# A change to a kernel

A Trainium2 kernel in Tile for eight cores. Each change is traced through the code before it is run; then its result is given, and at the end why.

## The inputs

From the reference program:

~~~python
D_MODEL = 1024
BATCH = 1
SEQ = 2048
DEPTH = 1
CHUNK = 64
Q_BLOCK = 128
EPS = 1e-6
D_MIX = D_MODEL
M_HEADS = 4
M_WIDTH = D_MIX // 2
M_HEAD_DIM = M_WIDTH // M_HEADS
CONV_WIDTH = 4
A_HEADS = 4
A_WIDTH = D_MIX - M_WIDTH
A_HEAD_DIM = A_WIDTH // A_HEADS
A_QK_DIM = A_HEAD_DIM // 2
IN_SIZES = (2 * M_WIDTH, M_WIDTH, M_WIDTH, M_HEADS, M_HEADS, A_WIDTH, A_WIDTH, A_WIDTH)
IN_COLS = sum(IN_SIZES)
IN_SPLITS = tuple(int(s) for s in np.cumsum(IN_SIZES)[:-1])
N_GROUPS = 4
EXPERTS_PER_GROUP = 8
N_EXPERTS = N_GROUPS * EXPERTS_PER_GROUP
TOP_K = 2
D_EXPERT = D_MODEL // 2
MOE_BLOCK = 256
kernel_name = 'hymba_mlstm_diffattn_hmoe_block'
_drawn_inputs = setup_float32
def setup_float32(seed: int = 0) -> dict:
    key = jax.random.key(0)
    ks = jax.random.split(key, 24)
    nrm = jax.random.normal
    f32 = jnp.float32
    L = DEPTH
    gain = lambda k, n: 1.0 + 0.01 * nrm(k, (L, n), f32)
    return {
        'x': nrm(ks[0], (BATCH, SEQ, D_MODEL), f32),
        'norm1_w': gain(ks[1], D_MODEL),
        'w_in': nrm(ks[2], (L, D_MODEL, IN_COLS), f32) * D_MODEL ** -0.5,
        'b_igate': 0.1 * nrm(ks[3], (L, M_HEADS), f32),
        'b_fgate': jnp.linspace(3.0, 6.0, M_HEADS, dtype=f32)[None, :] + 0.1 * nrm(ks[4], (L, M_HEADS), f32),
        'conv_w': nrm(ks[5], (L, CONV_WIDTH, 2 * M_WIDTH), f32) * CONV_WIDTH ** -0.5,
        'conv_b': 0.01 * nrm(ks[6], (L, 2 * M_WIDTH), f32),
        'm_norm_w': gain(ks[7], M_HEAD_DIM),
        'q_norm_w': gain(ks[8], A_QK_DIM),
        'k_norm_w': gain(ks[9], A_QK_DIM),
        'lambda_q1': 0.1 * nrm(ks[10], (L, A_QK_DIM), f32),
        'lambda_k1': 0.1 * nrm(ks[11], (L, A_QK_DIM), f32),
        'lambda_q2': 0.1 * nrm(ks[12], (L, A_QK_DIM), f32),
        'lambda_k2': 0.1 * nrm(ks[13], (L, A_QK_DIM), f32),
        'a_norm_w': gain(ks[14], A_HEAD_DIM),
        'w_out': nrm(ks[15], (L, D_MIX, D_MODEL), f32) * D_MIX ** -0.5,
        'norm2_w': gain(ks[16], D_MODEL),
        'w_group': nrm(ks[17], (L, D_MODEL, N_GROUPS), f32) * D_MODEL ** -0.5,
        'b_group': 0.01 * nrm(ks[18], (L, N_GROUPS), f32),
        'w_expert': nrm(ks[19], (L, D_MODEL, N_EXPERTS), f32) * D_MODEL ** -0.5,
        'b_expert': 0.01 * nrm(ks[20], (L, N_EXPERTS), f32),
        'w_gate': nrm(ks[21], (L, N_EXPERTS, D_MODEL, D_EXPERT), f32) * D_MODEL ** -0.5,
        'w_up': nrm(ks[22], (L, N_EXPERTS, D_MODEL, D_EXPERT), f32) * D_MODEL ** -0.5,
        'w_down': nrm(ks[23], (L, N_EXPERTS, D_EXPERT, D_MODEL), f32) * D_EXPERT ** -0.5,
    }
def setup_float32(seed=0):
    import zlib
    import numpy as np
    out = dict(_drawn_inputs(seed))
    spreads = {}
    factors = {'b_igate': 64.0,
     'conv_b': 4.506,
     'm_norm_w': 3.869,
     'q_norm_w': 5.106,
     'k_norm_w': 4.231,
     'lambda_q1': 5.857,
     'a_norm_w': 4.498,
     'norm2_w': 3.208,
     'b_group': 5.835,
     'b_expert': 4.807}
    for name, (base, spread) in spreads.items():
        noise = np.random.default_rng([zlib.crc32(name.encode()), seed]).standard_normal(out[name].shape)
        drawn = base * np.exp(spread * noise) if base else spread * noise
        out[name] = __import__('jax').numpy.asarray(drawn.astype(out[name].dtype))
    for name, factor in factors.items():
        out[name] = (out[name] * factor).astype(out[name].dtype)
    return out
def setup_inputs():
    return {k: jnp.asarray(v).astype(jnp.bfloat16) for k, v in setup_float32(0).items()}
~~~

## The kernel

This version passes the check below. Parts that the changes do not touch are left out, as marked.

~~~python
import math
from contextlib import ExitStack
import concourse.bass as bass
from concourse import mybir
A = mybir.AluOpType
AF = mybir.ActivationFunctionType
AX = mybir.AxisListType
F32 = mybir.dt.float32
BF = mybir.dt.bfloat16
F16 = mybir.dt.float16
I32 = mybir.dt.int32
U32 = mybir.dt.uint32
GROUPS = [list(range(8))]
DBG = False
EPS = 1e-6
CAP = 128
XC = 64
NEG = -30000.0
def input_shard_spec():
    return {}
def kernel(tc, ins, outs):
    nc = tc.nc
    V, S, G, T = nc.vector, nc.scalar, nc.gpsimd, nc.tensor
# ... lines 24 to 27 left out
    def dump(name, ap, shape, dt=F32):
        if DBG:
            d = nc.dram_tensor("dbg_" + name, list(shape), dt, kind="Internal")
            dma(out=d[tuple(slice(None) for _ in shape)], in_=ap)
    xall = [nc.dram_tensor(f"xall{a}", [1024, 1024], BF, kind="Internal") for a in range(2)]
    pc = [nc.dram_tensor(f"pc{a}", [1024, 1024], BF, kind="Internal") for a in range(2)]
    es = ExitStack()
    with es:
        per = es.enter_context(tc.sbuf_pool(name="per", bufs=1))
        ps = es.enter_context(tc.psum_pool(name="ps", bufs=2))
        sm = es.enter_context(tc.sbuf_pool(name="sm", bufs=2))
        def pst(tag, shape, dt=F32):
            return ps.tile(shape, dt, name="ps_" + tag, tag=tag)
        identf = per.tile([128, 128], F32, name="identf")
        G.memset(identf[:], 0.0)
        G.affine_select(out=identf[:], in_=identf[:], compare_op=A.not_equal, fill=1.0, base=0, pattern=[[-1, 128]], channel_multiplier=1)
        identb = per.tile([128, 128], BF, name="identb")
        V.tensor_copy(identb[:], identf[:])
        identh = per.tile([128, 128], F16, name="identh")
        V.tensor_copy(identh[:], identf[:])
        onesf = per.tile([128, 128], F32, name="onesf")
        V.memset(onesf[:], 1.0)
        onesh = per.tile([128, 128], F16, name="onesh")
        V.memset(onesh[:], 1.0)
        us = per.tile([128, 128], F32, name="us")
        G.affine_select(out=us[:], in_=onesf[:], compare_op=A.is_gt, fill=0.0, base=0, pattern=[[1, 128]], channel_multiplier=-1)
        cmask = per.tile([128, 4, 128], BF, name="cmask")
        G.memset(cmask[:], 0.0)
        G.affine_select(out=cmask[:], in_=cmask[:], compare_op=A.is_ge, fill=NEG, base=0, pattern=[[0, 4], [1, 128]], channel_multiplier=-1)
        mrow = per.tile([1, 2, 128], F16, name="mrow")
# ... lines 58 to 60 left out
        mhalf = per.tile([128, 16], F32, name="mhalf")
        V.memset(mhalf[:], -0.5)
        iota8 = per.tile([128, 8], F32, name="iota8")
        G.iota(iota8[:], pattern=[[1, 8]], base=0, channel_multiplier=0, allow_small_or_imprecise_dtypes=True)
        zer16 = per.tile([128, 128], F32, name="zer16")
        V.memset(zer16[:], 0.0)
        pidf = per.tile([128, 1], F32, name="pidf")
        V.tensor_copy(pidf[:], iota8[:, bass.ds(pid, 1)])
        i88 = per.tile([128, 4], F32, name="i88")
        V.tensor_scalar(out=i88[:], in0=iota8[:, 0:4], scalar1=8.0, scalar2=None, op0=A.mult)
        pg4 = per.tile([128, 4], F32, name="pg4")
        V.tensor_scalar(out=pg4[:], in0=i88[:], scalar1=pidf[:], scalar2=None, op0=A.add)
        usm1 = per.tile([128, 128], F16, name="usm1")
        V.tensor_scalar(out=usm1[:], in0=us[:], scalar1=-1.0, scalar2=None, op0=A.add)
        def rsqrt_into(outt, x, scale, eps, n):
            t = sm.tile([128, 16], F32, name="rst", tag="rst")
            V.tensor_scalar(out=t[:, 0:n], in0=x, scalar1=scale, scalar2=eps, op0=A.mult, op1=A.add)
            G.tensor_tensor(out=outt, in0=t[:, 0:n], in1=mhalf[:, 0:n], op=A.pow)
        def run(*gens):
            for g in gens:
                for _ in g:
                    pass
        def step(g, n=1):
            for _ in range(n):
                next(g, None)
        ENG = {mybir.EngineType.PE, mybir.EngineType.DVE, mybir.EngineType.Activation, mybir.EngineType.Pool}
# ... lines 87 to 91 left out
        oh16 = pB.tile([16, 16, 128], F16, name="oh16")
# ... lines 93 to 95 left out
        def load_x(i):
            t = pb2.tile([128, 1024], BF, name="xin", tag="xin", bufs=6)
            dma(out=t[:], in_=x[i * 128:(i + 1) * 128, :])
            xts.append(t)
        load_x(0)
        vr = per.tile([28, 128], BF, name="vr")
        dma(out=vr[0:8, :], in_=ins["norm1_w"][0].rearrange("(k p) -> k p", p=128))
        wv = ins["w_in"][0].rearrange("(k p) n -> p k n", p=128)
        wA = pP.tile([128, 8, 386], BF, name="wA")
        wG = pP.tile([128, 8, 8], BF, name="wG")
        wB = pP.tile([128, 8, 256], BF, name="wB")
# ... lines 107 to 116 left out
        bqk = pP.tile([128, 2, 64], BF, name="bqk")
# ... lines 118 to 128 left out
        bgt = per.tile([128, 2, 4], BF, name="bgt")
        dma(out=bgt[:, 0, :], in_=ins["b_igate"][0].partition_broadcast(128))
        dma(out=bgt[:, 1, :], in_=ins["b_fgate"][0].partition_broadcast(128))
        lamv = pP.tile([128, 4, 64], BF, name="lamv")
        for k, nme in enumerate(["lambda_q1", "lambda_k1", "lambda_q2", "lambda_k2"]):
            dma(out=lamv[:, k, :], in_=ins[nme][0].partition_broadcast(128))
        brb = per.tile([128, 36], BF, name="brb")
        dma(out=brb[:, 0:4], in_=ins["b_group"][0].partition_broadcast(128))
        dma(out=brb[:, 4:36], in_=ins["b_expert"][0].partition_broadcast(128))
        w2b = per.tile([128, 1024], BF, name="w2b")
        dma(out=w2b[:], in_=ins["norm2_w"][0].partition_broadcast(128))
        wrb = per.tile([128, 8, 36], BF, name="wrb")
        dma(out=wrb[:, :, 0:4], in_=ins["w_group"][0].rearrange("(k p) n -> p k n", p=128))
        dma(out=wrb[:, :, 4:36], in_=ins["w_expert"][0].rearrange("(k p) n -> p k n", p=128))
        xo = per.tile([128, 2, 1024], BF, name="xo")
        for a in range(2):
            dma(out=xo[:, a, :], in_=x[bass.ds(pid * 128 + a * 1024, 128), :])
        eg, eu, ed = {}, {}, {}
        def load_expert(pool, g, which="gu", gate=False):
            for nme, key, dct in (("g", "w_gate", eg), ("u", "w_up", eu)):
                if nme in which:
                    t = pool.tile([128, 8, 512], BF, name=f"e{nme}{g}")
                    if gate:
                        G.tensor_copy(t[0:1, 0, 0:1], rcv[1][0:1, 0, 0:1])
                    dma(out=t[:], in_=ins[key][0][bass.ds(pid + 8 * g, 1)].rearrange("e (k p) f -> p (e k) f", p=128))
                    dct[g] = t
        def load_down(pool, g):
            td = pool.tile([128, 4, 1024], BF, name=f"ed{g}")
            dma(out=td[:], in_=ins["w_down"][0][bass.ds(pid + 8 * g, 1)].rearrange("e (k p) f -> p (e k) f", p=128))
            ed[g] = td
        x1 = [per.tile([128, 1024], F32, name=f"x1{a}") for a in range(2)]
        zt = x1[0][:, 0:512].bitcast(BF)
        V.memset(x1[0][:, 0:512], 0.0)
        vc = per.tile([128, 28], F32, name="vc")
# ... lines 163 to 165 left out
        w1s = per.tile([128, 8], F32, name="w1s")
        V.tensor_scalar(out=w1s[:], in0=vc[:, 0:8], scalar1=32.0, scalar2=None, op0=A.mult)
        cw = per.tile([128, 10], F32, name="cw")
        wan = per.tile([128, 1], F32, name="wan")
        wqk = pP.tile([128, 64], F32, name="wqk")
        lp = pP.tile([128, 2, 64], F32, name="lp")
        lsum = per.tile([128, 2], F32, name="lsum")
        lexp = per.tile([128, 2], F32, name="lexp")
        neglam = per.tile([128, 1], F32, name="neglam")
        gb = per.tile([128, 2], F32, name="gb")
        brt = per.tile([128, 36], F32, name="brt")
        wr = per.tile([128, 8, 36], F32, name="wr")
# ... lines 178 to 193 left out
        oh8 = pP.tile([8, 4, 128], F16, name="oh8")
        oh8s = pP.tile([8, 4], F32, name="oh8s")
        V.tensor_reduce(out=oh8s[:], in_=identf[0:8, 0:8].rearrange("p (j h) -> p j h", h=2), axis=AX.X, op=A.add)
        V.tensor_copy(oh8[:], oh8s[:].unsqueeze(2).to_broadcast([8, 4, 128]))
        ss = pB.tile([128, 16], F32, name="ss")
        rs = pB.tile([128, 16], F32, name="rs")
        vx = pB.tile([128, 16, 129], F16, name="vx")
        mm = pB.tile([128, 16, 2, 65], F16, name="mm")
        gt = pB.tile([128, 16, 2], F32, name="gt")
        pre = [pP.tile([128, 3 + 2048], F16, name=f"pre{s}") for s in range(2)]
        qkT = [pB.tile([128, 2048], F16, name=f"qkT{s}") for s in range(2)]
        xT, QK, KB, QB, SD, rbs, qks, t4s = [], [], [], [], [], {}, {}, {}
        whi = pP.tile([128, 8, 386], F16, name="whi")
        wlo = pP.tile([128, 8, 130], F16, name="wlo")
        wB16 = pP.tile([128, 8, 256], F16, name="wB16")
        def stage_x(g):
            xTg = pb2.tile([128, 8, 512], BF, name="xT", tag="xT")
            xT.append(xTg)
            for j in range(4):
# ... lines 213 to 217 left out
                junk = pb2.tile([128, 1024], BF, name="junk", tag="junk")
                S.activation(out=junk[:], in_=xts[i][:], func=AF.Square, accum_out=ss[:, i:i + 1])
            t4 = pb2.tile([128, 4], F32, name="t4", tag="t4", bufs=3)
# ... lines 221 to 223 left out
            rhl = pb2.tile([128, 4, 2], F16, name="rhl", tag="rhl")
# ... lines 225 to 227 left out
        def stage_proj(g):
            xTg = xT[g]
            qk = pb2.tile([128, 4, 130], F32, name="qk", tag="qk")
# ... lines 231 to 245 left out
        def stage_qk(g):
            qk = qks[g]
            qv = qk[:, :, 0:128].rearrange("p j (c f) -> p j c f", c=2)
            sq = pb2.tile([128, 4, 2, 64], F32, name="sq", tag="sq", bufs=1)
            S.activation(out=sq[:], in_=qv, func=AF.Square)
            s8 = pb2.tile([128, 8], F32, name="s8", tag="s8")
            V.tensor_reduce(out=s8[:], in_=sq[:].rearrange("p j c f -> p (j c) f"), axis=AX.X, op=A.add)
            e4 = pb2.tile([128, 4], F32, name="e4", tag="e4")
            V.tensor_scalar(out=e4[:], in0=t4s[g][:], scalar1=64 * EPS, scalar2=None, op0=A.mult)
            V.tensor_tensor(out=s8[:].rearrange("p (j c) -> p j c", c=2), in0=s8[:].rearrange("p (j c) -> p j c", c=2), in1=e4[:].unsqueeze(2).to_broadcast([128, 4, 2]), op=A.add)
            rn = pb2.tile([128, 8], F32, name="rn", tag="rn")
            G.tensor_tensor(out=rn[:], in0=s8[:], in1=mhalf[:, 0:8], op=A.pow)
            rnv = rn[:].rearrange("p (j c) -> p j c", c=2)
            qn = pb2.tile([128, 4, 2, 64], F32, name="qn", tag="qn")
            V.tensor_tensor(out=qn[:], in0=qv, in1=rnv.unsqueeze(3).to_broadcast([128, 4, 2, 64]), op=A.mult)
            qw = pb2.tile([128, 4, 64], F32, name="qw", tag="qw")
            G.tensor_tensor(out=qw[:], in0=qn[:, :, 0, :], in1=wqk[:].unsqueeze(1).to_broadcast([128, 4, 64]), op=A.mult)
            SA = pb2.tile([128, 4, 2, 64], F16, name="SA", tag="SA")
            SB = pb2.tile([128, 4, 2, 64], F16, name="SB", tag="SB")
            SC = pb2.tile([128, 4, 65], F16, name="SC", tag="SC")
            SDg = pB.tile([128, 4, 65], F16, name=f"SD{g}")
# ... lines 267 to 273 left out
            QKg = pB.tile([128, 2, 512], F16, name=f"QK{g}")
            KBg = pB.tile([65, 512], F16, name=f"KB{g}")
# ... lines 276 to 286 left out
        def stage_mqk(g):
# ... lines 288 to 290 left out
            rrow = pb2.tile([8, 128], F16, name="rrow", tag="rrow")
# ... lines 292 to 295 left out
            rb = pb2.tile([128, 512], F32, name="rb", tag="rb")
            S.copy(rb[:], prb[:].rearrange("p a b -> p (a b)"))
            for s in range(2):
# ... lines 299 to 304 left out
                y = pb2.tile([128, 512], F32, name="y", tag="y")
# ... lines 306 to 308 left out
                th = pb2.tile([128, 512], F32, name="th", tag="th")
                S.activation(out=th[:], in_=y[:], func=AF.Tanh)
                V.scalar_tensor_tensor(out=qkT[s][:, o:o + 512], in0=th[:], scalar=1.0, in1=y[:], op0=A.add, op1=A.mult)
        snd = [per.tile([128, 8, 192], F16, name=f"snd{a}") for a in range(2)]
        rcv = [per.tile([128, 8, 192], F16, name="rcv")] * 2
        QBs = {}
        def attn_max(g, tag="mm"):
            nmx = pB.tile([128, 4, 4], F32, name="nmx", tag="nmx", bufs=2)
# ... lines 317 to 329 left out
            QBg = pB.tile([65, 512], F16, name="QB", tag="QB", bufs=3)
# ... lines 331 to 333 left out
        def attn(g, lo=0, hi=99):
# ... lines 335 to 341 left out
            def scores(kt):
                kg, kj = divmod(kt, 4)
                q0 = kj * 128 if kg == g else 0
                w = 512 - q0
                pS = pst("s", [128, 512])
                sc[kt] = (pS, q0, w)
                T.matmul(pS[:, 0:w], lhsT=QK[kg][:, 1, kj * 128:(kj + 1) * 128], rhs=QK[g][:, 0, q0:512], start=True, stop=False)
                T.matmul(pS[:, 0:w], lhsT=KB[kg][:, kj * 128:(kj + 1) * 128], rhs=QBg[:, q0:512], start=False, stop=True)
            for kt in range(lo, min(lo + 2, last)):
                scores(kt)
            for kt in range(lo, last):
                kg = kt // 4
                pS, q0, w = sc[kt]
                pT = pB.tile([128, 512], F16, name="pT", tag="pT", bufs=3)
# ... lines 356 to 365 left out
            rl = pB.tile([128, 4], F32, name="rl", tag="rl", bufs=2)
# ... lines 367 to 397 left out
        gif = pB.tile([128, 2, 16], F32, name="gif")
        for k in range(2):
            V.tensor_scalar(out=gif[:, k, :], in0=gt[:, :, k], scalar1=gb[:, k:k + 1], scalar2=None, op0=A.add)
        fab = pB.tile([128, 16], F32, name="fab")
        V.scalar_tensor_tensor(out=fab[:], in0=gif[:, 1, :], scalar=-1.0, in1=gif[:, 1, :], op0=A.mult, op1=A.min)
        fe = pB.tile([128, 16], F32, name="fe")
        S.activation(out=fe[:], in_=fab[:], func=AF.Exp)
        fl = pB.tile([128, 16], F32, name="fl")
        S.activation(out=fl[:], in_=fe[:], func=AF.Ln, bias=1.0)
        V.scalar_tensor_tensor(out=gif[:, 1, :], in0=gif[:, 1, :], scalar=0.0, in1=fl[:], op0=A.min, op1=A.subtract)
# ... lines 408 to 410 left out
        gr = pB.tile([16, 2, 128], F32, name="gr")
        V.tensor_copy(gr[:], pg[:])
        R3 = pB.tile([16, 3, 128], F32, name="R3")
        bi = pB.tile([16, 128], F32, name="bi")
        V.tensor_tensor_scan(out=bi[:], data0=gr[:, 1, :], data1=zer16[0:16, :], initial=0.0, op0=A.add, op1=A.add)
        po1 = pst("tp", [16, 1])
        T.matmul(po1[:], lhsT=us[0:16, 0:16], rhs=bi[:, 127:128], start=True, stop=True)
        off = pB.tile([16, 1], F32, name="off")
        V.tensor_copy(off[:], po1[:])
        V.tensor_scalar(out=R3[:, 2, :], in0=bi[:], scalar1=off[:], scalar2=None, op0=A.add)
        V.tensor_tensor(out=R3[:, 0, :], in0=gr[:, 0, :], in1=R3[:, 2, :], op=A.subtract)
        cm = pB.tile([16, 128], F32, name="cm")
        V.tensor_tensor_scan(out=cm[:], data0=R3[:, 0, :], data1=R3[:, 0, :], initial=0.0, op0=A.max, op1=A.max)
        po2 = pst("tp", [1, 16])
        T.matmul(po2[:], lhsT=cm[:, 127:128], rhs=identf[0:16, 0:16], start=True, stop=True)
        mrw = pB.tile([1, 17], F32, name="mrw")
        V.memset(mrw[:, 0:1], 0.0)
        trow = pB.tile([1, 16], F32, name="trow")
        V.tensor_copy(trow[:], po2[:])
        V.tensor_tensor_scan(out=mrw[:, 1:17], data0=trow[:], data1=trow[:], initial=0.0, op0=A.max, op1=A.max)
        po3 = pst("tp", [16, 1])
        T.matmul(po3[:], lhsT=mrw[:, 0:16], rhs=onesf[0:1, 0:1], start=True, stop=True)
        mpc = pB.tile([16, 1], F32, name="mpc")
        V.tensor_copy(mpc[:], po3[:])
        V.tensor_scalar(out=R3[:, 1, :], in0=cm[:], scalar1=mpc[:], scalar2=None, op0=A.max)
        nml = pB.tile([16, 2, 128], F16, name="nml")
        V.tensor_scalar(out=nml[:, 0, :], in0=R3[:, 1, :], scalar1=-1.0, scalar2=None, op0=A.mult)
        V.scalar_tensor_tensor(out=nml[:, 1, :], in0=R3[:, 1, :], scalar=-1.0, in1=nml[:, 0, :], op0=A.mult, op1=A.subtract)
        pbc = pst("tp", [128, 17])
        T.matmul(pbc[:], lhsT=onesf[0:1, :], rhs=mrw[:], start=True, stop=True)
        mbc = pB.tile([128, 17], F32, name="mbc")
# ... lines 442 to 445 left out
        tok = pB.tile([128, 3, 16], F32, name="tok")
        V.tensor_copy(tok[:], pt3[:])
        LSC = -0.5 * math.log(128.0)
        ab = pB.tile([128, 16], F32, name="ab")
        V.tensor_scalar(out=ab[:], in0=tok[:, 0, :], scalar1=LSC, scalar2=None, op0=A.add)
        ge = pB.tile([128, 4, 16], F32, name="ge")
        V.tensor_tensor(out=ge[:, 0, :], in0=tok[:, 0, :], in1=mbc[:, 1:17], op=A.subtract)
        V.scalar_tensor_tensor(out=ge[:, 1, :], in0=mbc[:, 0:16], scalar=LSC, in1=tok[:, 1, :], op0=A.add, op1=A.subtract)
        V.tensor_tensor(out=ge[:, 2, :], in0=mbc[:, 0:16], in1=mbc[:, 1:17], op=A.subtract)
        V.scalar_tensor_tensor(out=ge[:, 3, :], in0=tok[:, 2, :], scalar=-1.0, in1=tok[:, 1, :], op0=A.mult, op1=A.subtract)
        V.tensor_scalar(out=ge[:, 3, :], in0=ge[:, 3, :], scalar1=85.0, scalar2=None, op0=A.min)
        gx = pB.tile([128, 4, 16], F32, name="gx")
# ... lines 458 to 474 left out
        pd2 = es.enter_context(tc.sbuf_pool(name="pd2", bufs=2))
        esC = ExitStack()
        pC = esC.enter_context(tc.sbuf_pool(name="pC", bufs=2))
        wo = pC.tile([128, 8, 1024], BF, name="wo", bufs=1)
# ... lines 479 to 481 left out
        def mlstm(g):
# ... lines 483 to 486 left out
            ktok = pb2.tile([128, 4, 128], F16, name="ktok", tag="ktok")
            S.copy(ktok[:], pk[:])
            wvt = pb2.tile([128, 4, 65], F16, name="wvt", tag="wvt")
# ... lines 490 to 493 left out
            for j in range(4):
                i = 4 * g + j
                C = pb2.tile([128, 65], F32, name="C", tag="C")
# ... lines 497 to 500 left out
                Ch = pb2.tile([128, 65], F16, name="Ch", tag="Ch", bufs=6)
# ... lines 502 to 508 left out
            D = pb2.tile([128, 4, 128], F32, name="D", tag="D", bufs=1)
# ... lines 510 to 515 left out
            Pm = pb2.tile([128, 4, 128], F16, name="Pm", tag="Pm")
# ... lines 517 to 520 left out
            nt = pb2.tile([128, 4, 65], F32, name="nt", tag="nt", bufs=1)
# ... lines 522 to 528 left out
            ni = pb2.tile([128, 4, 65], F32, name="ni", tag="ni", bufs=1)
# ... lines 530 to 532 left out
            dn = pb2.tile([128, 4], F32, name="dn", tag="dn")
# ... lines 534 to 536 left out
            rc = pb2.tile([128, 4], F32, name="rc", tag="rc")
            V.reciprocal(rc[:], dn[:])
            tg_ = pb2.tile([128, 4, 64], F32, name="tg", tag="tg", bufs=1)
            S.activation(out=tg_[:], in_=mm[:, 4 * g:4 * g + 4, 1, 0:64], func=AF.Tanh, scale=0.5)
            hh = pb2.tile([128, 4, 64], F32, name="hh", tag="hh", bufs=1)
# ... lines 542 to 547 left out
        h2 = [per.tile([128, 1024], BF, name=f"h2{a}") for a in range(2)]
        rt = [per.tile([128, 8], F32, name=f"rt{a}") for a in range(2)]
        rall = per.tile([128, 2, 8, 8], F32, name="rall")
        gp = per.tile([128, 8], F32, name="gp")
# ... lines 552 to 554 left out
        def exchange_in(a):
            with tc.collective(replica_groups=GROUPS, shared_outs=[rcv[a][:]], sems=1) as cc:
                inc = cc.remote_dma_broadcast_einops(rcv[a][:], snd[a][:], remote_sem=cc.sems[0], rearrange="R p S f -> S p R f")
                cc.wait_inc(cc.sems[0], inc, acquire=[rcv[a][:]])
        cst = {}
        def c1(a):
            rv = rcv[a][:].rearrange("p (h c) f -> p h c f", c=2)
            of = pC.tile([128, 4, 128], F32, name="of", tag="of", bufs=1)
            sqa = pC.tile([128, 2, 512], F32, name="sqa", tag="c4", bufs=1)
            s8 = pC.tile([128, 8], F32, name="s8c", tag="s8")
# ... lines 565 to 569 left out
            rn = pC.tile([128, 8], F32, name="rnc", tag="rn")
            rsqrt_into(rn[:], s8[:], 1.0 / 128, EPS, 8)
            yield
            hc = pC.tile([128, 1024], F16, name="hc", tag="hc", bufs=1)
# ... lines 574 to 578 left out
        def c23(a):
# ... lines 580 to 583 left out
            hT = pC.tile([128, 8, 128], F16, name="hT", tag="hT", bufs=1)
# ... lines 585 to 587 left out
            s2 = pC.tile([128, 2], F32, name="s2", tag="s2")
            junk = pC.tile([128, 1024], F16, name="junk2", tag="hc", bufs=1)
            x1T = pC.tile([128, 8, 128], F32, name="x1T", tag="c4", bufs=1)
            def x1t(hf):
                pt = pst("s", [128, 4, 128])
                for k in range(4):
                    kt = hf * 4 + k
                    T.transpose(pt[:, k, :], x1[a][:, kt * 128:(kt + 1) * 128], identf[:])
                S.copy(x1T[:, hf * 4:hf * 4 + 4, :], pt[:])
# ... lines 597 to 608 left out
            s2s = pC.tile([128, 1], F32, name="s2s", tag="s2s")
            V.tensor_tensor(out=s2s[:], in0=s2[:, 0:1], in1=s2[:, 1:2], op=A.add)
            r2 = pC.tile([128, 1], F32, name="r2", tag="r2")
# ... lines 612 to 622 left out
            lg = pC.tile([128, 32], F32, name="lg", tag="lg")
            V.scalar_tensor_tensor(out=lg[:], in0=pl[:, 4:36], scalar=r2[:], in1=brt[:, 4:36], op0=A.mult, op1=A.add)
            m8 = pC.tile([128, 8], F32, name="m8", tag="m8")
            V.max(out=m8[:], in_=gp[:])
            i8 = pC.tile([128, 8], U32, name="i8", tag="i8")
            V.max_index(out=i8[:], in_max=m8[:], in_values=gp[:])
            nm = pC.tile([128, 1], F32, name="nm", tag="nm")
            V.tensor_scalar(out=nm[:], in0=m8[:, 0:1], scalar1=-1.0, scalar2=None, op0=A.mult)
            ee = pC.tile([128, 4], F32, name="ee", tag="ee")
            sg = pC.tile([128, 1], F32, name="sg", tag="sg")
            S.activation(out=ee[:], in_=gp[:, 0:4], func=AF.Exp, bias=nm[:], accum_out=sg[:])
            g8 = pC.tile([128, 1], F32, name="g8", tag="g8")
            V.tensor_scalar(out=g8[:], in0=i8[:, 0:1], scalar1=8.0, scalar2=None, op0=A.mult)
            ohg = pC.tile([128, 4], F32, name="ohg", tag="ohg")
            V.tensor_scalar(out=ohg[:], in0=i88[:], scalar1=g8[:], scalar2=None, op0=A.is_equal)
            el = pC.tile([128, 4, 8], F32, name="el", tag="el")
            V.tensor_tensor(out=el[:], in0=lg[:].rearrange("p (g e) -> p g e", g=4), in1=ohg[:].unsqueeze(2).to_broadcast([128, 4, 8]), op=A.mult)
            e8 = pC.tile([128, 8], F32, name="e8", tag="e8")
            V.tensor_reduce(out=e8[:], in_=el[:].rearrange("p g e -> p e g"), axis=AX.X, op=A.add)
            t8 = pC.tile([128, 8], F32, name="t8", tag="t8")
            V.max(out=t8[:], in_=e8[:])
            dd = pC.tile([128, 1], F32, name="dd", tag="dd")
            V.tensor_tensor(out=dd[:], in0=t8[:, 1:2], in1=t8[:, 0:1], op=A.subtract)
            S.activation(out=dd[:], in_=dd[:], func=AF.Exp)
            j8 = pC.tile([128, 8], U32, name="j8", tag="j8")
            V.max_index(out=j8[:], in_max=t8[:], in_values=e8[:])
            V.tensor_scalar(out=rt[a][:, 0:2], in0=j8[:, 0:2], scalar1=g8[:], scalar2=None, op0=A.add)
            dv = pC.tile([128, 1], F32, name="dv", tag="dv")
# ... lines 651 to 655 left out
        def exchange_h2(a, n):
            ns = slice(n * 512, (n + 1) * 512)
            xo_v = xall[a][:, ns].rearrange("(r p) d -> p r d", r=8)
            with tc.collective(replica_groups=GROUPS, shared_outs=[xall[a][:, ns]], sems=1) as cc:
                inc = cc.remote_dma_broadcast_einops(xo_v, h2[a][:, ns], remote_sem=cc.sems[0], repeat="R p d -> S p R d")
                cc.wait_inc(cc.sems[0], inc, acquire=[xall[a][:, ns]])
        def exchange_rt(a):
            with tc.collective(replica_groups=GROUPS, shared_outs=[rall[:, a]], sems=1, stream="rt") as cc:
                inc = cc.remote_dma_broadcast_einops(rall[:, a], rt[a][:], remote_sem=cc.sems[0], repeat="R p e -> S p R e")
                cc.wait_inc(cc.sems[0], inc, acquire=[rall[:, a]])
        iot = pM.tile([128, 4 * CAP], F16, name="iot")
        G.iota(iot[:], pattern=[[301, 4], [1, CAP]], base=1, channel_multiplier=0, allow_small_or_imprecise_dtypes=True)
        goff = pM.tile([128, 4], F32, name="goff")
        G.iota(goff[:], pattern=[[301, 4]], base=1, channel_multiplier=0, allow_small_or_imprecise_dtypes=True)
        rstm = pM.tile([128, 4, 8], F32, name="rstm")
        V.memset(rstm[:], 1.0)
        V.memset(rstm[:, :, 0:1], 0.0)
        val = pM.tile([128, 2, 8, 4], F16, name="val")
        G.iota(val[:, :, :, 0], pattern=[[0, 2], [128, 8]], base=0, channel_multiplier=1, allow_small_or_imprecise_dtypes=True)
        G.memset(val[:, :, :, 3:4], 1.0)
        NXB = (1024 - CAP) // XC
        iox = pM.tile([128, 4, NXB], F32, name="iox")
        G.iota(iox[:], pattern=[[0, 4], [XC, NXB]], base=CAP, channel_multiplier=0, allow_small_or_imprecise_dtypes=True)
        def slot_index(psl, nb, rows=128):
            idx = pM.tile([rows, nb], I32, name=f"idx{nb}", tag=f"idx{nb}", bufs=1)
            V.tensor_copy(idx[:], psl[:, :, 0])
            return idx
        def finish_slots(psl, nb, sidx, wsl, rows=128):
            sv = pM.tile([rows, nb, 4], F32, name=f"sv{nb}", tag=f"sv{nb}", bufs=1)
            V.tensor_copy(sv[:], psl[:])
            sif = pM.tile([rows, nb], F32, name=f"sif{nb}", tag=f"sif{nb}", bufs=1)
            V.tensor_scalar(out=sif[:], in0=sv[:, :, 3], scalar1=-4096.0, scalar2=4096.0, op0=A.mult, op1=A.add)
            V.tensor_tensor(out=sidx[:], in0=sif[:], in1=sv[:, :, 0], op=A.add)
            V.tensor_tensor(out=wsl[:], in0=sv[:, :, 1], in1=sv[:, :, 2], op=A.add)
        disp = {}
        def dispatch_tiles(a):
            mt = lambda name, shape, dt=F32: pM.tile(shape, dt, name=f"{name}{a}")
            disp[a] = dict(xg=[pd2.tile([128, 1024], BF, name="xg", tag="xg", bufs=4) for _ in range(4)], sidx=mt("sidx", [128, 4], I32),
                           wsl=mt("wsl", [128, 4]), cb=mt("cb", [128, 5]), nxi=mt("nxi", [128, 1], I32), osl=mt("osl", [128, 8]))
        def dispatch(a, tag):
            o = disp[a]
            mt = lambda name, shape, dt=F32: pM.tile(shape, dt, name=name, tag=name, bufs=1)
            ra = rall[:, a]
            va = val[:, a]
            eq = mt("eq", [128, 2, 4, 8])
            V.tensor_tensor(out=eq[:], in0=ra[:, :, 0:2].rearrange("p t k -> p k t").unsqueeze(2).to_broadcast([128, 2, 4, 8]),
                            in1=pg4[:].unsqueeze(1).unsqueeze(3).to_broadcast([128, 2, 4, 8]), op=A.is_equal)
            mk = mt("mk", [128, 4, 8], F16)
            V.tensor_tensor(out=mk[:], in0=eq[:, 0], in1=eq[:, 1], op=A.add)
# ... lines 705 to 707 left out
            pcu = pst(tag, [128, 4, 9])
            T.matmul(pcu[:, :, 0:8], lhsT=onesh[:], rhs=incl[:], start=True, stop=False, skip_group_check=True)
            T.matmul(pcu[:, :, 0:8], lhsT=usm1[:], rhs=mk[:], start=False, stop=True, skip_group_check=True)
            T.matmul(pcu[:, :, 8:9], lhsT=onesh[:], rhs=incl[:, :, 7:8], start=False, stop=True, skip_group_check=True)
            eqw = mt("eqw", [128, 2, 4, 8])
            V.tensor_tensor(out=eqw[:], in0=ra[:, :, 2:4].rearrange("p t k -> p k t").unsqueeze(2).to_broadcast([128, 2, 4, 8]), in1=eq[:], op=A.mult)
            ws = mt("ws", [128, 8])
            V.tensor_reduce(out=ws[:], in_=eqw[:].rearrange("p k g t -> p t (k g)"), axis=AX.X, op=A.add)
            V.tensor_scalar(out=va[:, :, 1], in0=ws[:], scalar1=0.5, scalar2=None, op0=A.mult)
            V.scalar_tensor_tensor(out=va[:, :, 2], in0=ws[:], scalar=0.5, in1=va[:, :, 1], op0=A.mult, op1=A.subtract)
            yield
            key = mt("key", [128, 4, 8])
            V.scalar_tensor_tensor(out=key[:], in0=pcu[:, :, 0:8], scalar=300.0, in1=goff[:].unsqueeze(2).to_broadcast([128, 4, 8]), op0=A.min, op1=A.add)
            V.tensor_tensor(out=key[:], in0=key[:], in1=mk[:], op=A.mult)
            sl = mt("sl", [128, 8])
            V.tensor_reduce(out=sl[:], in_=key[:].rearrange("p g t -> p t g"), axis=AX.X, op=A.add)
            psl = pst(tag, [128, 4, 4])
            for t in range(8):
                oh = pd2.tile([128, 4 * CAP], F16, name="oh", tag="oh", bufs=2)
                V.tensor_scalar(out=oh[:], in0=iot[:], scalar1=sl[:, t:t + 1], scalar2=None, op0=A.is_equal)
                for sb in range(4):
                    T.matmul(psl[:, sb, :], lhsT=oh[:, sb * 128:(sb + 1) * 128], rhs=va[:, t, :], start=(t == 0 and sb == 0), stop=(t == 7), skip_group_check=True)
                if t == 3:
                    yield
            idx = slot_index(psl, 4)
            for g in range(4):
                G.indirect_dma_start(out=o["xg"][g][:], out_offset=None, in_=xall[a][:, :], in_offset=bass.IndirectOffsetOnAxis(ap=idx[:, g:g + 1], axis=0))
            yield
            finish_slots(psl, 4, o["sidx"], o["wsl"])
            pos = mt("pos", [128, 4, 9])
            V.tensor_copy(pos[:], pcu[:])
            yield
            ex = mt("ex", [128, 4, NXB])
            V.tensor_tensor(out=ex[:], in0=pos[:, :, 8:9].to_broadcast([128, 4, NXB]), in1=iox[:], op=A.is_gt)
# ... lines 742 to 748 left out
            ox = mt("ox", [128, 4, 8])
            V.scalar_tensor_tensor(out=ox[:], in0=pos[:, :, 0:8], scalar=float(CAP), in1=mk[:], op0=A.is_ge, op1=A.mult)
            cbs = mt("cbs", [128, 4])
            V.tensor_scalar(out=cbs[:], in0=cb[:, 0:4], scalar1=float(XC), scalar2=1.0 - CAP, op0=A.mult, op1=A.add)
            ov = mt("ov", [128, 4, 8])
            V.tensor_tensor(out=ov[:], in0=pos[:, :, 0:8], in1=cbs[:].unsqueeze(2).to_broadcast([128, 4, 8]), op=A.add)
# ... lines 755 to 759 left out
        def turn(xg, n=CAP):
            xgT = pd2.tile([128, 8, n], BF, name=f"xgT{n}", tag=f"xgT{n}", bufs=2 if n == CAP else 1)
            pt = pst("tp", [128, 8, n], BF)
            for kt in range(8):
                T.transpose(pt[:, kt, :], xg[0:n, kt * 128:(kt + 1) * 128], identb[0:n, 0:n])
            V.tensor_copy(xgT[:], pt[:])
            return xgT
        def up(key, xgT, wg, wu, n=CAP):
            hid = pd2.tile([128, 4, CAP], BF, name="hid", tag="hid")
            hids[key] = hid
            pg_ = pst("mm", [128, 4, n])
            pu_ = pst("s", [128, 4, n])
            for f in range(4):
                for kt in range(8):
                    T.matmul(pg_[:, f, :], lhsT=wg[:, kt, f * 128:(f + 1) * 128], rhs=xgT[:, kt, :], start=(kt == 0), stop=(kt == 7))
                for kt in range(8):
                    T.matmul(pu_[:, f, :], lhsT=wu[:, kt, f * 128:(f + 1) * 128], rhs=xgT[:, kt, :], start=(kt == 0), stop=(kt == 7))
                yield
                if f % 2 == 1:
                    fs = slice(f - 1, f + 1)
                    sl_ = pd2.tile([128, 2, CAP], F32, name="sl_", tag="sl_")
                    S.activation(out=sl_[:, :, 0:n], in_=pg_[:, fs, :], func=AF.Tanh, scale=0.5)
                    V.scalar_tensor_tensor(out=sl_[:, :, 0:n], in0=sl_[:, :, 0:n], scalar=1.0, in1=pg_[:, fs, :], op0=A.add, op1=A.mult)
                    V.tensor_tensor(out=hid[:, fs, 0:n], in0=pu_[:, fs, :], in1=sl_[:, :, 0:n], op=A.mult)
                    yield
        def down(key, a, wd, sidx, wsl, n=CAP):
            hid = hids[key]
            y = pd2.tile([128, 1024], BF, name="yo", tag="yo")
            for h in range(2):
# ... lines 789 to 791 left out
                if h == 0:
                    S.activation(out=y[0:n, 0:512], in_=py[:], func=AF.Copy, scale=wsl)
                    yield
                else:
                    V.tensor_scalar(out=y[0:n, 512:1024], in0=py[:], scalar1=wsl, scalar2=None, op0=A.mult)
            G.indirect_dma_start(out=pc[a][:, :], out_offset=bass.IndirectOffsetOnAxis(ap=sidx, axis=0), in_=y[0:n, :], in_offset=None, bounds_check=1023, oob_is_err=False)
            yield
        def ffn_up(a, g, xgT):
            return up((a, g), xgT, eg[g], eu[g])
        def ffn_down(a, g):
            o = disp[a]
            yield from down((a, g), a, ed[g], o["sidx"][:, g:g + 1], o["wsl"][:, g:g + 1])
        xs, xw = {}, {0: {}}
        def extra_prep(a, tag, ctr=None):
            o = disp[a]
            mt = lambda name, shape, dt=F32: pM.tile(shape, dt, name=name, tag=name, bufs=1)
            osl, cbx = o["osl"], mt("cbx", [128, 4])
            if ctr is None:
                V.tensor_scalar(out=cbx[:], in0=o["cb"][:, 1:5], scalar1=0.0, scalar2=None, op0=A.is_le)
            else:
                osl = mt("sls", [128, 8])
                V.tensor_scalar(out=osl[:], in0=o["osl"][:], scalar1=ctr[:], scalar2=None, op0=A.subtract)
                V.tensor_scalar(out=cbx[:], in0=o["cb"][:, 1:5], scalar1=float(XC), scalar2=ctr[:], op0=A.mult, op1=A.is_le)
            oh = pd2.tile([128, 8, XC], F16, name="oh", tag="oh", bufs=2)
            V.tensor_tensor(out=oh[:], in0=iot[:, 0:XC].unsqueeze(1).to_broadcast([128, 8, XC]), in1=osl[:].unsqueeze(2).to_broadcast([128, 8, XC]), op=A.is_equal)
            gf = mt("gf", [128, 1])
            V.tensor_reduce(out=gf[:], in_=cbx[:], axis=AX.X, op=A.add)
            V.tensor_scalar(out=gf[:], in0=gf[:], scalar1=3.0, scalar2=8.0, op0=A.min, op1=A.mult)
            ei = mt("ei%s" % (a if ctr is None else "L"), [128, 1], I32)
            V.tensor_tensor(out=ei[:], in0=gf[:], in1=pidf[:], op=A.add)
            xs[a] = (None, None, None, ei)
            yield
            psl = pst(tag, [XC, 1, 4])
            for t in range(8):
                T.matmul(psl[:, 0, :], lhsT=oh[:, t, :], rhs=val[:, a, t, :], start=(t == 0), stop=(t == 7))
            idx = slot_index(psl, 1, XC)
            xg = pd2.tile([XC, 1024], BF, name="xg5", tag="xg5", bufs=1) if ctr is None else pd2.tile([XC, 1024], BF, name="xgl", tag="yo")
            G.indirect_dma_start(out=xg[:], out_offset=None, in_=xall[a][:, :], in_offset=bass.IndirectOffsetOnAxis(ap=idx[:, 0:1], axis=0))
            sf = a if ctr is None else "L"
            sidx, wsl = mt(f"xsidx{sf}", [XC, 1], I32), mt(f"xwsl{sf}", [XC, 1])
            finish_slots(psl, 1, sidx, wsl, XC)
            xs[a] = (xg, sidx, wsl, ei)
        def extra_expert(a):
            return nc.values_load(xs[a][3][0:1, 0:1], engines=[mybir.EngineType.SP], min_val=0, max_val=31)
        def load_extra(e, w, which, gate=None):
            for nme in which:
                t, key = w[nme], {"g": "w_gate", "u": "w_up", "d": "w_down"}[nme]
                if gate is not None:
                    G.tensor_copy(t[0:1, 0, 0:1], gate)
                dma(out=t[:], in_=ins[key][0][bass.ds(e, 1)].rearrange("e (k p) f -> p (e k) f", p=128))
        def extra_up(a):
            return up(("x", a), turn(xs[a][0], XC), xw[a]["g"], xw[a]["u"], XC)
        def extra_down(a):
            yield from down(("x", a), a, xw[a]["d"], xs[a][1][:, 0:1], xs[a][2][:, 0:1], XC)
        def more_blocks(a):
            n = nc.values_load(disp[a]["nxi"][0:1, 0:1], min_val=0, max_val=16)
            keep = xs.get(a), xw[a]
            with tc.If(n > 1, preferred_fallthrough_block=False):
                xw[a] = xw[0]
                ctr = pM.tile([128, 1], F32, name=f"ctr{a}")
                V.memset(ctr[:], float(XC))
                with tc.For_i(1, n, 1):
                    run(extra_prep(a, "mm", ctr))
                    load_extra(extra_expert(a), xw[0], "gud")
                    run(extra_up(a), extra_down(a))
                    V.tensor_scalar(out=ctr[:], in0=ctr[:], scalar1=float(XC), scalar2=None, op0=A.add)
            xs[a], xw[a] = keep
        def ret_in(a, rp):
            src = pc[a][:, :].rearrange("(s p) d -> p s d", s=8)
            with tc.collective(replica_groups=GROUPS, shared_outs=[rp[0][:], rp[1][:]], sems=2) as cc:
                incs = [cc.remote_dma_broadcast_einops(rp[n][:], src[:, :, n * 512:(n + 1) * 512], remote_sem=cc.sems[n], rearrange="R p S d -> S p R d") for n in range(2)]
                for n in range(2):
                    cc.wait_inc(cc.sems[n], incs[n], acquire=[rp[n][:]])
        def ret_sum(a, rp):
            fo = [pR.tile([128, 512], BF, name=f"fo{a}{n}", tag=f"fo{n}") for n in range(2)]
            for n in range(2):
                pf = pst("o", [128, 512])
                for r in range(8):
                    T.matmul(pf[:], lhsT=identb[:], rhs=rp[n][:, r, :], start=(r == 0), stop=(r == 7))
                V.tensor_tensor(out=fo[n][:], in0=pf[:], in1=x1[a][:, n * 512:(n + 1) * 512], op=A.add)
            return fo
        def ret_out(a, rp, ev):
            fo = ret_sum(a, rp)
            with tc.collective(replica_groups=GROUPS, shared_outs=[ev[0][:], ev[1][:]], sems=2, stream="ret") as cc:
                incs = [cc.remote_dma_broadcast_einops(ev[n][:], fo[n][:], remote_sem=cc.sems[n], repeat="R p d -> S p R d") for n in range(2)]
                for n in range(2):
                    cc.wait_inc(cc.sems[n], incs[n], acquire=[ev[n][:]])
            for n in range(2):
                dma(out=out[0, a * 1024:(a + 1) * 1024, n * 512:(n + 1) * 512].rearrange("(r p) d -> p r d", r=8), in_=ev[n][:])
        exchange_in(0)
        attn_max(2)
        run(c1(0))
        attn(2, 0, 6)
        run(c23(0))
        attn(2, 6)
        attn_max(3)
        mlstm(2)
        mlstm(3)
        dispatch_tiles(0)
        run(dispatch(0, "mm"))
        run(extra_prep(0, "mm"))
        attn(3)
        exchange_in(1)
        esB.close()
        pD = es.enter_context(tc.sbuf_pool(name="pD", bufs=1, side="right", reuse_waits="tile"))
        with tc.manual_schedule(engines=ENG):
            load_expert(pD, 2, "u", gate=True)
            load_down(pD, 2)
            load_expert(pD, 3)
            load_down(pD, 3)
            xw[0].update({n: pD.tile([128, 8, 512], BF, name="x" + n) for n in "gu"})
            xg = disp[0]["xg"]
            xt0 = turn(xg[0])
            xt1 = turn(xg[1])
            u = [ffn_up(0, 0, xt0), ffn_up(0, 1, xt1)]
            d = [ffn_down(0, g) for g in range(4)]
            k1, k2 = c1(1), c23(1)
# ... lines 909 to 911 left out
            step(u[1], 3)
            run(k1)
            step(u[1], 3)
            step(k2)
            run(d[0])
            step(k2, 2)
            xt2 = turn(xg[2])
            step(k2)
            step(d[1])
            run(k2)
            esC.close()
            pR = es.enter_context(tc.sbuf_pool(name="pR", bufs=1, reuse_waits="tile"))
            rp = [pR.tile([128, 8, 512], BF, name=f"rp{n}") for n in range(2)]
            xw[0]["d"] = pR.tile([128, 4, 1024], BF, name="xd")
            xe = extra_expert(0)
            load_extra(xe, xw[0], "gud", rall[0:1, 1, 0, 0:1])
            run(d[1])
            xt3 = turn(xg[3])
            dispatch_tiles(1)
            u2, u3 = ffn_up(0, 2, xt2), ffn_up(0, 3, xt3)
            dp = dispatch(1, "tp")
            step(u2, 5)
            step(dp)
            step(u2)
            step(d[2])
            step(u3)
            step(dp)
            step(u3, 2)
            step(dp)
            run(d[2])
            step(u3, 3)
            step(dp)
            xe_t = turn(xs[0][0], XC)
            ux = up(("x", 0), xe_t, xw[0]["g"], xw[0]["u"], XC)
            step(ux, 3)
            run(d[3])
            step(ux, 3)
            xg = disp[1]["xg"]
            xt0 = turn(xg[0])
            run(extra_down(0))
            run(dp)
        xw[1] = {"g": eg[0], "u": eu[0], "d": ed[0]}
        more_blocks(0)
        more_blocks(1)
        ret_in(0, rp)
        with tc.manual_schedule(engines=ENG):
            u = [ffn_up(1, 0, xt0)]
            p1 = extra_prep(1, "tp")
            step(p1)
            step(u[0], 3)
            xt1 = turn(xg[1])
            step(u[0], 3)
            run(p1)
            xe1 = extra_expert(1)
            load_extra(xe1, xw[1], "gu")
            u1 = ffn_up(1, 1, xt1)
            step(u1, 3)
            run(ffn_down(1, 0))
            load_extra(xe1, xw[1], "d")
            xt2 = turn(xg[2])
            step(u1, 3)
            u2 = ffn_up(1, 2, xt2)
            step(u2, 3)
            run(ffn_down(1, 1))
            xt3 = turn(xg[3])
            step(u2, 3)
            ret_out(0, rp, (eg[1], eu[1]))
            u3 = ffn_up(1, 3, xt3)
            step(u3, 3)
            run(ffn_down(1, 2))
            xt = turn(xs[1][0], XC)
            step(u3, 3)
            ux = up(("x", 1), xt, xw[1]["g"], xw[1]["u"], XC)
            step(ux, 3)
            run(ffn_down(1, 3))
            step(ux, 3)
            run(extra_down(1))
            ret_in(1, rp)
            ret_out(1, rp, (xw[0]["g"], xw[0]["u"]))
~~~

## The check

Each version is built for the chip and then run in the instruction-level simulator with its race detector on. The run must end, and the outputs must be finite and agree with the reference within bounds. A version can fail by a data race, a semaphore race, a deadlock, NaN or inf, wrong values, a read of memory that it has not written, or a refusal by the build. The simulator fills memory that was never written with NaN and refuses most reads of bytes that still belong to an earlier tile. Tile gives a tile its slot at its first write; tiles of one tag take their slots in the order in which the code first writes them, while other ready work may be reordered; a deadlock over slots is found when the kernel is built. The race detector takes semaphore waits and drains, with what follows from them, as order. Queue order serves between TensorE's matmuls and transposes, except in the row-tile case below; on another engine it does not order a compute instruction's write after an earlier compute instruction's read, whatever the distance. It also counts as data races, when nothing orders them, two engines on one PSUM bank and 32-partition quadrant, reads included; two matmuls from different row tiles of one tiling mode into one bank and quadrant; and two Pool instructions in which different Q7 cores both read or both write the same 16 partitions, the cores being counted from each operand's start partition. A wait on an engine's compute instruction covers its earlier compute instructions. Most reads of SBUF or PSUM bytes last written under another tensor's name are refused, padding included.

## Change 1, to the kernel above

~~~diff
--- before.py
+++ after.py
@@ -722,13 +722,19 @@
             sl = mt("sl", [128, 8])
             V.tensor_reduce(out=sl[:], in_=key[:].rearrange("p g t -> p t g"), axis=AX.X, op=A.add)
             psl = pst(tag, [128, 4, 4])
+            ohs = {}
+            def onehot(t):
+                ohs[t] = pd2.tile([128, 4 * CAP], F16, name="oh", tag="oh", bufs=2)[:] if a == 0 else rp[0][:, t, :].bitcast(F16)
+                V.tensor_scalar(out=ohs[t], in0=iot[:], scalar1=sl[:, t:t + 1], scalar2=None, op0=A.is_equal)
+            if a == 1:
+                for t in range(8):
+                    onehot(t)
+                yield
             for t in range(8):
-                oh = pd2.tile([128, 4 * CAP], F16, name="oh", tag="oh", bufs=2)
-                V.tensor_scalar(out=oh[:], in0=iot[:], scalar1=sl[:, t:t + 1], scalar2=None, op0=A.is_equal)
+                if a == 0:
+                    onehot(t)
                 for sb in range(4):
-                    T.matmul(psl[:, sb, :], lhsT=oh[:, sb * 128:(sb + 1) * 128], rhs=va[:, t, :], start=(t == 0 and sb == 0), stop=(t == 7), skip_group_check=True)
-                if t == 3:
-                    yield
+                    T.matmul(psl[:, sb, :], lhsT=ohs[t][:, sb * 128:(sb + 1) * 128], rhs=va[:, t, :], start=(t == 0 and sb == 0), stop=(t == 7), skip_group_check=True)
             idx = slot_index(psl, 4)
             for g in range(4):
                 G.indirect_dma_start(out=o["xg"][g][:], out_offset=None, in_=xall[a][:, :], in_offset=bass.IndirectOffsetOnAxis(ap=idx[:, g:g + 1], axis=0))
@@ -900,6 +906,8 @@
             load_expert(pD, 3)
             load_down(pD, 3)
             xw[0].update({n: pD.tile([128, 8, 512], BF, name="x" + n) for n in "gu"})
+            xe = extra_expert(0)
+            load_extra(xe, xw[0], "g")
             xg = disp[0]["xg"]
             xt0 = turn(xg[0])
             xt1 = turn(xg[1])
@@ -923,39 +931,42 @@
             pR = es.enter_context(tc.sbuf_pool(name="pR", bufs=1, reuse_waits="tile"))
             rp = [pR.tile([128, 8, 512], BF, name=f"rp{n}") for n in range(2)]
             xw[0]["d"] = pR.tile([128, 4, 1024], BF, name="xd")
-            xe = extra_expert(0)
-            load_extra(xe, xw[0], "gud", rall[0:1, 1, 0, 0:1])
+            load_extra(xe, xw[0], "u", rall[0:1, 1, 0, 0:1])
             run(d[1])
             xt3 = turn(xg[3])
             dispatch_tiles(1)
             u2, u3 = ffn_up(0, 2, xt2), ffn_up(0, 3, xt3)
             dp = dispatch(1, "tp")
-            step(u2, 5)
+            step(u2, 2)
+            step(dp)
+            step(u2, 2)
             step(dp)
             step(u2)
+            step(dp)
+            load_extra(xe, xw[0], "d", disp[1]["xg"][3][0:1, 0:1])
+            step(u2)
+            step(u3, 3)
             step(d[2])
-            step(u3)
-            step(dp)
-            step(u3, 2)
             step(dp)
             run(d[2])
+            xe_t = turn(xs[0][0], XC)
             step(u3, 3)
-            step(dp)
-            xe_t = turn(xs[0][0], XC)
+            run(dp)
             ux = up(("x", 0), xe_t, xw[0]["g"], xw[0]["u"], XC)
             step(ux, 3)
             run(d[3])
-            step(ux, 3)
             xg = disp[1]["xg"]
             xt0 = turn(xg[0])
+            step(ux, 3)
+            xw[1] = {"g": eg[0], "u": eu[0], "d": ed[0]}
+            u = [ffn_up(1, 0, xt0)]
+            step(u[0], 2)
             run(extra_down(0))
-            run(dp)
-        xw[1] = {"g": eg[0], "u": eu[0], "d": ed[0]}
         more_blocks(0)
         more_blocks(1)
         ret_in(0, rp)
         with tc.manual_schedule(engines=ENG):
-            u = [ffn_up(1, 0, xt0)]
+            step(u[0])
             p1 = extra_prep(1, "tp")
             step(p1)
             step(u[0], 3)
~~~

### Trace

1. The diff, hunk by hunk.
 - `dispatch`: the one-hots go through `onehot(t)`. For `a == 0` it uses the `oh` tag; for `a == 1` it uses `rp[0][:, t, :].bitcast(F16)`. All eight are written ahead of a new yield, and the yield at `t == 3` is gone.
 - Before `xg = disp[0]["xg"]`: `extra_expert(0)` and an ungated load of `xw[0]["g"]` move up.
 - After `rp`: only "u" is loaded there, gated on `rall`.
 - Schedule: the steps of `u2`, `u3`, `d[2]`, `dp` and `ux` are reordered. "d" is loaded after the gathers, gated on `disp[1]["xg"][3]`. `run(dp)` comes earlier.
 - `u = [ffn_up(1, 0, xt0)]` is created and advanced two steps ahead of `more_blocks`. Afterwards a single `step(u[0])` remains at the head of the second block.

2. Shapes and names of the new one-hot. `rp[0]` is `[128, 8, 512]` BF. Row `t` is 512 two-byte elements, and `4 * CAP` = 512 F16, so the bitcast keeps shape and bytes; `x1[0][:, 0:512].bitcast(BF)` already uses this form across element sizes. For t=0 columns 0:512 of the row block are written; t=3 and t=7 lie 3072 and 7168 bytes in, so nothing overlaps. Each matmul reads `ohs[t][:, sb*128:(sb+1)*128]`, written by the VectorE `tensor_scalar` of that same `t` through the same tile. `iot` runs to 3·301+1+127 = 1031, exact in F16. For `a == 0` the name `rp` is never evaluated. For `a == 1`, `dispatch` is called after `rp` exists.

3. Can `rp[0]` be written this early? Its slot comes from `pR`, over memory that `esC.close()` released. The readers of `pC` tiles (`c1(1)`, `c23(1)`) are all traced before that close by `run(k1)` and `run(k2)`, and `reuse_waits="tile"` names a wait on the old tiles. The first write is now VectorE's instead of the remote DMA's. Its waits point only at earlier work, so no cycle arises.

4. Could a peer's returns land in `rp[0]` while this core's TensorE still reads one-hots there? `ret_in(0, rp)` is traced after the `psl` matmuls and lists `shared_outs=[rp[0][:], rp[1][:]]`. Declaring the tile to the collective ties a peer's permission to this core's earlier accesses. The same declaration guards the second use, when `ret_in(1, rp)` overwrites what `ret_sum(0)` read. Locally, `cc.wait_inc(..., acquire=[rp[n][:]])` precedes the reads. The remote write after these reads is therefore ordered.

5. Yield count of `dp`. The yields are: (1) after `pcu` and `ws`; (2) after eight one-hots; (3) after the gathers; (4) after `pos`. The steps are one after `step(u2, 2)`, one after the next `step(u2, 2)`, one after `step(u2)`, one after the first `step(d[2])`, then `run(dp)`. The gate on `xg[3]` follows the third, so its gather is already traced and the GpSimd copy reads landed bytes through a tracked dependency. Source and destination are one BF element on partition 0; `xd` is then overwritten by its DMA, which is tracked as write after write. Parts of the end of `dispatch` are left out and rest on no guess here.

6. PSUM tag `tp`, two slots: `pcu` takes one at step 1 and `psl` the other at its first matmul, in step 3. Is there a `turn` between step 1 and step 4? Between them stand only `u2` steps, the load, `step(u3, 3)` and `step(d[2])`. `up` uses `mm` and `s`; the line of `down` that allocates `py` is left out, but the old order too stepped `d[2]` while both were held. `xe_t = turn(...)` comes after `finish_slots` and `V.tensor_copy(pos[:], pcu[:])`. Both slots can be free by then.

7. `u2` steps: 2+2+1+1 = 6, its full count (f0, f1, act, f2, f3, act), so `hid` for (0,2) is complete before `step(d[2])`. `u3` takes 3+3, `ux` 3+3. Tag `hid`, two slots: (0,2) and (0,3) live together. `run(d[2])` frees one before `ux` writes its own at step 3, and `run(d[3])` frees the other. `extra_down(0)` follows all six `ux` steps.

8. `u[0]` across `more_blocks`. Two steps do f0 and f1 into one `mm` bank and one `s` bank; `hid` for (1,0) is not written yet, so it holds no slot. Does the conditional block then starve? In it, `extra_prep(a, "mm", ctr)` writes `psl` into `mm`, and `up` later writes `pg_` in `mm` and `pu_` in `s`. One slot of each tag is held by `u[0]` until after the blocks, leaving one of each. `psl` is released by `slot_index` and `finish_slots`, which need nothing from `pg_`. `pg_` then takes that free slot, and `pu_` takes the single free `s`. Slots come from a free pool rather than by fixed rotation, so the held bank is not demanded. One `hid`, `xgT64` and `oh` each suffice per trip.

9. Accumulation state of the held banks. f0 and f1 closed with `stop=(kt == 7)`. The `start` of f1 clears bits over its bank without touching data, as the Trainium skill's PSUM page says, so f0 survives until the tanh reads it. The extra blocks use another bank. Resumption is `step(u[0])` (act, yield 3), then `step(u[0], 3)`: 2+1+3 = 6, and `ffn_down(1, 0)` comes later.

10. Weights under `u[0]`: it reads `eg[0]` and `eu[0]`. `more_blocks(1)` rebinds `xw[1]` to `xw[0]`, so the loop writes `xw[0]` only, then restores it. `load_extra(xe1, xw[1], "gu")` comes after all six steps and overwrites under a tracked dependency.

11. Early load of "g". `extra_expert(0)` reads `xs[0][3]`, the `ei0` tile that `run(extra_prep(0, "mm"))` wrote earlier. The value is loaded on SP and serves three DMAs. The definition of `dma` is left out, but the old line paired the same load with it. The destination in `pD` waits on the closed `pB` tiles as `load_expert(3)` does. The dropped `rall` gate protected no bytes of `xw[0]["g"]`; its DMA has no earlier reader in that tile. The "d" gate holds SP until a gather that depends on exchanges traced earlier, so no loop closes.

12. Slots of `xg`: the four new tiles are first written at dp step 3, after `xt3 = turn(xg[3])` read the last old one. `xt0 = turn(xg[0])` uses `xgT128` with two slots; `xt2` and `xt3` were last read by `u2` and `u3`, both finished.

13. Weighing. No place led to a fault. The riskiest new access is the one-hot borrowing `rp[0]` ahead of the peers' returns, closed by `shared_outs=[rp[0][:], rp[1][:]]` in `ret_in`. Next is the pair of PSUM banks held over the conditional blocks, where one free slot per tag is enough. The forecast is that the version should pass.

Verdict before the run: it passes the check (chance of passing: 85 in 100).

### Result

The version deadlocked.

~~~text
concourse.bass_interp.DeadlockException: Deadlock detected!
Tile ps_mm_3367 (needed by I-3341, BassTileConditionalBlock from kernel.py::855) is waiting for a slot of tag 'mm' of pool 'ps' (bufs=2); only 1 of that tag's slots is held (by ps_mm_3276), but this control-flow block can't start until as many are free as its body uses.
If the tiles on a line above must be live at the same time, raise bufs= for their tag or give some of them another tag.
Core 0, ins I-3520, BassTileConditionalBlock from kernel.py::855 deadlocked waiting for instruction I-3477, InstMatmult from kernel.py::782 to complete in instruction I-3520
Core 0, ins I-3520, BassTileConditionalBlock from kernel.py::855 deadlocked waiting for instruction I-3427, InstMatmult from kernel.py::782 to complete in instruction I-3520
Core 0, ins I-3520, BassTileConditionalBlock from kernel.py::855 deadlocked waiting for instruction I-3402, InstDMACopy from kernel.py::847 to complete in instruction I-3520
Core 0, ins I-3520, BassTileConditionalBlock from kernel.py::855 deadlocked waiting for instruction I-3440, InstMatmult from kernel.py::780 to complete in instruction I-3520
Core 0, ins I-3520, BassTileConditionalBlock from kernel.py::855 deadlocked waiting for instruction I-3453, InstMatmult from kernel.py::780 to complete in instruction I-3520
Core 0, ins I-3520, BassTileConditionalBlock from kernel.py::855 deadlocked waiting for instruction I-3491, InstMatmult from kernel.py::797 to complete in instruction I-3520
Core 0, ins I-3520, BassTileCondit
~~~

## Trying a fix

The message's block, `BassTileConditionalBlock` at line 855, is the `tc.If` of `more_blocks`. It starts only when as many `mm` slots are free as its body uses. The body writes `psl` through `extra_prep(a, "mm", ctr)` and `pg_` in `up`, and the tag has two slots. `ps_mm_3276` holds one; it is very likely the `pg_` of `u[0]`, whose remaining matmuls and tanh are traced after the blocks. Those steps cannot release it first, so `ps_mm_3367` never gets its slot. The added `step(u[0], 2)` sets this off. The message is cut within the list of pending instructions. One repair is to leave no `mm` bank open across either block. Finishing `u[0]` beforehand does so and keeps its matmuls early; postponing it would give that up.

~~~diff
--- before.py
+++ after.py
@@ -961,5 +961,5 @@
             xw[1] = {"g": eg[0], "u": eu[0], "d": ed[0]}
             u = [ffn_up(1, 0, xt0)]
-            step(u[0], 2)
+            run(u[0])
             run(extra_down(0))
         more_blocks(0)
@@ -967,10 +967,7 @@
         ret_in(0, rp)
         with tc.manual_schedule(engines=ENG):
-            step(u[0])
             p1 = extra_prep(1, "tp")
             step(p1)
-            step(u[0], 3)
             xt1 = turn(xg[1])
-            step(u[0], 3)
             run(p1)
             xe1 = extra_expert(1)
~~~

Both banks of `u[0]` are read out before the blocks, so both `mm` slots can be free. What stays live instead is `hid` of (1,0): one of two slots, while each block body writes one `hid`. Before the blocks, `run(d[3])` frees the slot it needs beside that of ("x", 0). The weights `eg[0]` and `eu[0]` are not rewritten until later. The main risk is a fault in the reordered steps that the deadlock hid. Chance of passing: 80 in 100.

The patched version passed the check.

The run confirms that finishing `u[0]` before the blocks clears the deadlock and that the one `hid` left live fits; the patched version was not run on a chip. It cures the fault for the check. It gives up the interleaving after the blocks: `step(p1)` and `run(p1)` now have only `xt1 = turn(xg[1])` between them. The moved steps and their removal behind the blocks were not tested apart.

## Why change 1 failed

The rule that decides the case comes from the message: a control-flow block "can't start until as many are free as its body uses". It strikes at the first call, `more_blocks(0)`, because the slot is held before it. In the kernel before the change, `u = [ffn_up(1, 0, xt0)]` stood after the blocks, so no half-finished expert held a slot across them.

On a chip. The build stops while the instructions are being ordered, so no program exists and nothing reaches a chip.

The trace in hindsight. Step 8 asked the right question and closed it wrongly: "`psl` is released by `slot_index` and `finish_slots`" and "`pg_` then takes that free slot". That assumes the tiles of the body get slots one at a time while the block runs, with one slot reused in turn. The block is admitted as a unit and must find free all the slots that its body uses.

The printed code gave the count: at least two `pst` calls with tag `mm` in the body, against one free slot. The line of `down` that takes `py` is left out, so its tag is not seen here; the two printed calls already exceed the one free slot. Step 8 itself recorded that the other is held "until after the blocks". Step 13 repeated the error as "one free slot per tag is enough".

Step 9's reasoning about accumulation bits did not decide the case, because the order it describes was never reached. The patched version passed, so no second fault showed behind the first.

To carry over. When a change leaves a tile in use across a control-flow block, here through a half-run generator across a `tc.If`, count per tag the slots still held at the block by tiles that its body does not use and the slots that its body uses; the two together must fit in `bufs`. Here two tiles whose uses follow one another in the code still counted as two slots.
